# Prefetch of the first four `zm` weight tiles during the first block's RMS statistics, with their low parts split on VectorE

A Trainium2 kernel in Tile, reviewed for correctness before it was run.

## The reference

~~~python
import math
import jax, jax.numpy as jnp
from jax import lax
import numpy as np
D_MODEL = 1024
BATCH = 1
SEQ = 2048
DEPTH = 1
N_META = 16
D_SSD = D_MODEL
SSD_HEAD_DIM = 64
SSD_HEADS = D_SSD // SSD_HEAD_DIM
SSD_GROUPS = 4
SSD_STATE = 128
SSD_CONV_K = 4
SSD_CHUNK = 128
SSD_CONV_DIM = D_SSD + 2 * SSD_GROUPS * SSD_STATE
GLA_HEADS = 4
GLA_DK = D_MODEL // 2
GLA_DV = D_MODEL
GLA_HEAD_K = GLA_DK // GLA_HEADS
GLA_HEAD_V = GLA_DV // GLA_HEADS
GLA_GATE_RANK = 16
GLA_GATE_TEMP = 16.0
GLA_CHUNK = 64
N_BRANCH = 2
D_BRANCH = D_MODEL
IN_WIDTHS = (
    D_SSD,
    SSD_CONV_DIM,
    SSD_HEADS,
    GLA_DK,
    GLA_DK,
    GLA_DV,
    GLA_DV,
    GLA_GATE_RANK,
    N_BRANCH * D_MODEL,
)
N_IN = sum(IN_WIDTHS)
EPS = 1e-6
kernel_name = "hybrid_ssd_gla_gated_merge"
def rmsnorm(x, w):
    xf = x.astype(jnp.float32)
    y = xf * lax.rsqrt(jnp.mean(xf * xf, axis=-1, keepdims=True) + EPS)
    return (y * w).astype(x.dtype)
def split_cols(t, widths):
    out, start = [], 0
    for w in widths:
        out.append(t[..., start:start + w])
        start += w
    return out
def causal_depthwise_conv(x, w, b):
    k = w.shape[0]
    out = lax.conv_general_dilated(
        x, w[:, None, :].astype(x.dtype), window_strides=(1,), padding=[(k - 1, 0)],
        dimension_numbers=('NWC', 'WIO', 'NWC'), feature_group_count=x.shape[-1])
    return out + b
def ssd_chunked(x, dt, a, bmat, cmat, chunk, state0):
    b, l, h, p = x.shape
    n = bmat.shape[-1]
    nc = l // chunk
    xc = x.reshape(b, nc, chunk, h, p)
    bc = bmat.reshape(b, nc, chunk, h, n)
    cc = cmat.reshape(b, nc, chunk, h, n)
    dtc = dt.reshape(b, nc, chunk, h)
    da = (dt * a.astype(jnp.float32)).reshape(b, nc, chunk, h).transpose(0, 3, 1, 2)
    da_cum = jnp.cumsum(da, axis=-1)
    causal = jnp.tril(jnp.ones((chunk, chunk), dtype=bool))
    seg = da_cum[..., :, None] - da_cum[..., None, :]
    decay = jnp.exp(jnp.where(causal, seg, -jnp.inf))
    scores = jnp.einsum('bzthn,bzshn->bhzts', cc, bc)
    y_diag = jnp.einsum('bhzts,bzsh,bzshp->bzthp', scores * decay, dtc, xc)
    decay_to_end = jnp.exp(da_cum[..., -1:] - da_cum)
    states = jnp.einsum('bzshn,bhzs,bzsh,bzshp->bzhpn', bc, decay_to_end, dtc, xc)
    chunk_decay = jnp.exp(da_cum[..., -1])
    def step(s, inp):
        st, dec = inp
        return dec[..., None, None] * s + st, s
    final, prev = lax.scan(step, state0,
                           (states.transpose(1, 0, 2, 3, 4), chunk_decay.transpose(2, 0, 1)))
    prev = prev.transpose(1, 0, 2, 3, 4)
    y_off = jnp.einsum('bzthn,bzhpn,bhzt->bzthp', cc, prev, jnp.exp(da_cum))
    return (y_diag + y_off).reshape(b, l, h, p), final
def gla_chunked(q, k, v, log_a, chunk, state0):
    b, l, h, dk = q.shape
    nc = l // chunk
    def to_chunks(t):
        return t.reshape(b, nc, chunk, h, t.shape[-1]).transpose(1, 0, 3, 2, 4)
    qc, kc, vc = to_chunks(q), to_chunks(k), to_chunks(v)
    gc = jnp.cumsum(to_chunks(log_a).astype(jnp.float32), axis=3)
    causal = jnp.tril(jnp.ones((chunk, chunk), dtype=bool))[:, :, None]
    def step(s, inp):
        qi, ki, vi, gi = inp
        o_inter = jnp.einsum('bhtk,bhkv->bhtv', qi * jnp.exp(gi), s)
        rel = gi[:, :, :, None, :] - gi[:, :, None, :, :]
        rel = jnp.exp(jnp.where(causal, rel, -jnp.inf))
        att = jnp.einsum('bhtk,bhsk,bhtsk->bhts', qi, ki, rel)
        o_intra = jnp.einsum('bhts,bhsv->bhtv', att, vi)
        g_last = gi[:, :, -1]
        k_dec = ki * jnp.exp(g_last[:, :, None, :] - gi)
        s_new = jnp.exp(g_last)[..., None] * s + jnp.einsum('bhsk,bhsv->bhkv', k_dec, vi)
        return s_new, o_inter + o_intra
    final, o = lax.scan(step, state0, (qc, kc, vc, gc))
    return o.transpose(1, 0, 3, 2, 4).reshape(b, l, h, vc.shape[-1]), final
def hybrid_layer(hres, norm_w, w_in, conv_w, conv_b, dt_bias, a_log, d_skip, ssd_norm_w,
                 gla_gate_w2, gla_gate_b, gla_norm_w, w_branch, w_out):
    b, l, _ = hres.shape
    m = N_META
    u = rmsnorm(hres, norm_w)
    proj = jnp.einsum('bld,dn->bln', u, w_in)
    z, xbc, dt_raw, q, k, v, g_gla, a_lr, merge_g = split_cols(proj, IN_WIDTHS)
    xbc = jax.nn.silu(causal_depthwise_conv(xbc, conv_w, conv_b))
    xs, bm, cm = split_cols(xbc, (D_SSD, SSD_GROUPS * SSD_STATE, SSD_GROUPS * SSD_STATE))
    xs = xs.reshape(b, l, SSD_HEADS, SSD_HEAD_DIM)
    rep = SSD_HEADS // SSD_GROUPS
    bm = jnp.repeat(bm.reshape(b, l, SSD_GROUPS, SSD_STATE), rep, axis=2)
    cm = jnp.repeat(cm.reshape(b, l, SSD_GROUPS, SSD_STATE), rep, axis=2)
    dt = jax.nn.softplus((dt_raw + dt_bias).astype(jnp.float32))
    a = -jnp.exp(a_log.astype(jnp.float32))
    s0 = jnp.zeros((b, SSD_HEADS, SSD_HEAD_DIM, SSD_STATE), jnp.float32)
    y_m, s_m = ssd_chunked(xs[:, :m], dt[:, :m], a, bm[:, :m], cm[:, :m], N_META, s0)
    y_r, _ = ssd_chunked(xs[:, m:], dt[:, m:], a, bm[:, m:], cm[:, m:], SSD_CHUNK, s_m)
    y = jnp.concatenate([y_m, y_r], axis=1) + d_skip[:, None] * xs
    y = y.reshape(b, l, D_SSD) * jax.nn.silu(z)
    y_ssd = rmsnorm(y.reshape(b, l, SSD_GROUPS, D_SSD // SSD_GROUPS),
                    ssd_norm_w.reshape(SSD_GROUPS, -1)).reshape(b, l, D_SSD)
    q = q.reshape(b, l, GLA_HEADS, GLA_HEAD_K) * (GLA_HEAD_K ** -0.5)
    k = k.reshape(b, l, GLA_HEADS, GLA_HEAD_K)
    v = v.reshape(b, l, GLA_HEADS, GLA_HEAD_V)
    gate_logit = jnp.einsum('blr,rk->blk', a_lr, gla_gate_w2) + gla_gate_b
    log_a = (jax.nn.log_sigmoid(gate_logit.astype(jnp.float32)) / GLA_GATE_TEMP)
    log_a = log_a.reshape(b, l, GLA_HEADS, GLA_HEAD_K)
    st0 = jnp.zeros((b, GLA_HEADS, GLA_HEAD_K, GLA_HEAD_V), jnp.float32)
    o_m, st_m = gla_chunked(q[:, :m], k[:, :m], v[:, :m], log_a[:, :m], N_META, st0)
    o_r, _ = gla_chunked(q[:, m:], k[:, m:], v[:, m:], log_a[:, m:], GLA_CHUNK, st_m)
    o = rmsnorm(jnp.concatenate([o_m, o_r], axis=1), gla_norm_w)
    y_gla = o.reshape(b, l, GLA_DV) * jax.nn.silu(g_gla)
    branches = jnp.stack([y_ssd.astype(y_gla.dtype), y_gla], axis=2)
    branch_proj = jnp.einsum('blnc,ncd->blnd', branches, w_branch)
    gates = jax.nn.sigmoid(merge_g.reshape(b, l, N_BRANCH, D_MODEL))
    merged = jnp.sum(gates * branch_proj, axis=2)
    return hres + jnp.einsum('bld,de->ble', merged, w_out)
def setup_inputs(seed: int = 0) -> dict:
    key = jax.random.key(seed)
    ks = jax.random.split(key, 16)
    f32 = jnp.float32
    nrm = jax.random.normal
    x = nrm(ks[0], (BATCH, SEQ, D_MODEL), f32)
    meta_tokens = nrm(ks[1], (N_META, D_MODEL), f32)
    norm_w = 1.0 + 0.02 * nrm(ks[2], (DEPTH, D_MODEL), f32)
    w_in = nrm(ks[3], (DEPTH, D_MODEL, N_IN), f32) * D_MODEL ** -0.5
    conv_w = nrm(ks[4], (DEPTH, SSD_CONV_K, SSD_CONV_DIM), f32) * SSD_CONV_K ** -0.5
    conv_b = 0.02 * nrm(ks[5], (DEPTH, SSD_CONV_DIM), f32)
    dt_init = jnp.exp(jax.random.uniform(ks[6], (DEPTH, SSD_HEADS), f32,
                                         minval=math.log(1e-3), maxval=math.log(1e-1)))
    dt_bias = dt_init + jnp.log(-jnp.expm1(-dt_init))
    a_log = jnp.log(jax.random.uniform(ks[7], (DEPTH, SSD_HEADS), f32, minval=1.0, maxval=16.0))
    d_skip = 1.0 + 0.1 * nrm(ks[8], (DEPTH, SSD_HEADS), f32)
    ssd_norm_w = 1.0 + 0.02 * nrm(ks[9], (DEPTH, D_SSD), f32)
    gla_gate_w2 = nrm(ks[10], (DEPTH, GLA_GATE_RANK, GLA_DK), f32) * GLA_GATE_RANK ** -0.5
    gla_gate_b = 0.5 * nrm(ks[11], (DEPTH, GLA_DK), f32)
    gla_norm_w = 1.0 + 0.02 * nrm(ks[12], (DEPTH, GLA_HEAD_V), f32)
    w_branch = nrm(ks[13], (DEPTH, N_BRANCH, D_BRANCH, D_MODEL), f32) * D_BRANCH ** -0.5
    w_out = nrm(ks[14], (DEPTH, D_MODEL, D_MODEL), f32) * D_MODEL ** -0.5
    final_norm_w = 1.0 + 0.02 * nrm(ks[15], (D_MODEL,), f32)
    return {"x": x, "meta_tokens": meta_tokens, "norm_w": norm_w, "w_in": w_in,
            "conv_w": conv_w, "conv_b": conv_b, "dt_bias": dt_bias, "a_log": a_log,
            "d_skip": d_skip, "ssd_norm_w": ssd_norm_w, "gla_gate_w2": gla_gate_w2,
            "gla_gate_b": gla_gate_b, "gla_norm_w": gla_norm_w, "w_branch": w_branch,
            "w_out": w_out, "final_norm_w": final_norm_w}
def reference(x, meta_tokens, norm_w, w_in, conv_w, conv_b, dt_bias, a_log, d_skip, ssd_norm_w,
              gla_gate_w2, gla_gate_b, gla_norm_w, w_branch, w_out, final_norm_w):
    b = x.shape[0]
    meta = jnp.broadcast_to(meta_tokens.astype(x.dtype)[None], (b, N_META, D_MODEL))
    h = jnp.concatenate([meta, x], axis=1)
    for i in range(DEPTH):
        h = hybrid_layer(h, norm_w[i], w_in[i], conv_w[i], conv_b[i], dt_bias[i], a_log[i],
                         d_skip[i], ssd_norm_w[i], gla_gate_w2[i], gla_gate_b[i], gla_norm_w[i],
                         w_branch[i], w_out[i])
    return rmsnorm(h, final_norm_w)[:, N_META:]
_drawn_inputs = setup_inputs
def setup_inputs(seed=0):
    import zlib
    import numpy as np
    out = dict(_drawn_inputs(seed))
    spreads = {}
    factors = {'norm_w': 3.013,
     'conv_b': 19.448,
     'ssd_norm_w': 200.0,
     'gla_norm_w': 106.192,
     'final_norm_w': 23.433,
     'd_skip': 62.073}
    for name, (base, spread) in spreads.items():
        noise = np.random.default_rng([zlib.crc32(name.encode()), seed]).standard_normal(out[name].shape)
        drawn = base * np.exp(spread * noise) if base else spread * noise
        out[name] = __import__('jax').numpy.asarray(drawn.astype(out[name].dtype))
    for name, factor in factors.items():
        out[name] = (out[name] * factor).astype(out[name].dtype)
    return out
~~~

## The kernel before

This version passed the check below.

Parts that the change does not touch are left out, as marked.

~~~python
from contextlib import ExitStack, nullcontext
import concourse.bass as bass
import concourse.tile as tile
from concourse import mybir
from concourse._compat import with_exitstack
F32 = mybir.dt.float32
F32R = mybir.dt.float32r
BF16 = mybir.dt.bfloat16
U8 = mybir.dt.uint8
AF = mybir.ActivationFunctionType
ALU = mybir.AluOpType
P = 128
D = 1024
KT = 8
META = 16
BLK = 512
NCH = BLK // P
SG = 4
GH = 4
NH = 16
EPS = 1e-6
NWR = 4
NSQ = 5
NT4 = 5
NACT = 8
NC1 = 6
SPINS = (24, 8, 10)
LEVELS = (64, 32, 16, 8, 4, 2)
NMSK = len(LEVELS) + 1
QSCALE = 128.0 ** -0.5
ITEMP = 1.0 / 16.0
T_SSD = 0
T_GLA = 16
T_GATE = 32
@with_exitstack
def trunk_kernel(ctx: ExitStack, tc: tile.TileContext, xm, xmt, w_feat, w_tok, w_zm, w_br, w_o,
# ... lines 37 to 41 left out
    def mk(pool, shape, dt, tag, **kw):
        cnt[0] += 1
        return pool.tile(shape, dt, tag=tag, name=f"{tag}_{cnt[0]}", **kw)
    base = ctx.enter_context(tc.tile_pool(name="base", bufs=1))
    wdram = ctx.enter_context(tc.tile_pool(name="wdram", bufs=1, space=bass.MemoryType.DRAM))
    dpool = ctx.enter_context(tc.tile_pool(name="dpool", bufs=2, space=bass.MemoryType.DRAM))
    mhalf = base.tile([P, 4], F32, name="mhalf")
    cst = base.tile([P, 4, P], F32, name="cst")
    hgw = base.tile([P, 2], F32, name="hgw")
    end_ot = base.tile([P, NCH, 256], F32, name="end_ot")
    end_gs = [base.tile([P, BLK], F32, name=f"end_g{j}") for j in range(2)]
    nc.vector.memset(mhalf, -0.5)
    def left(name):
        return wdram.tile([P, BLK], F32, tag=name, name=name, bufs=1)
    u_left = [[left(f"u_{b}_{kt}") for kt in range(KT)] for b in range(nblk)]
    y_left = [[[left(f"y{n}_{b}_{kt}") for kt in range(KT)] for b in range(nblk)] for n in range(2)]
    HB = BLK // 2
    UNIT = 2 * BLK
    nsb = seq // UNIT
    def make_sums(pool, tag, nb, braw, sums, j, c, store):
# ... lines 62 to 67 left out
        for o, x, y in ((b11, b12, b11), (b12, b22, b12), (b22, b22, b11), (b21, b21, b22)):
            (nc.vector if store is None else nc.gpsimd).tensor_tensor(o, x, y, op=ALU.subtract)
        if store is None:
            for dst, src in zip(sums, pair):
                late_store(dst[j][:, :, cs], src, 2)
            return
        yield
        yield
        for dst, src in zip(sums, pair):
            store.dma_start(dst[j][:, :, cs], src)
    stores, step_no = {}, [0]
    def late_store(dst, src, lag=1):
        stores.setdefault(step_no[0] + lag, []).append((dst, src))
    def new_sums(name):
        return [[wdram.tile([P, 2, BLK], F32, tag=f"{name}_t{i}_{j}", name=f"{name}_t{i}_{j}", bufs=1)
# ... lines 83 to 95 left out
        b = 2 * s + 2
        if b < nblk:
            beside.update({(b, 0): ("b", 0, s), (b, 4): ("b", 1, s)})
        else:
            late += [("b", 0, s), ("b", 1, s)]
        if 0 < s:
            beside[b - 1, 0] = ("g", s)
    first = ExitStack()
    early = first.enter_context(tc.tile_pool(name="early", bufs=2))
    upool = first.enter_context(tc.tile_pool(name="upool", bufs=2))
    wpool = first.enter_context(tc.tile_pool(name="wpool", bufs=3))
    bpool = first.enter_context(tc.tile_pool(name="bpool", bufs=1))
    wk = first.enter_context(tc.tile_pool(name="wk", bufs=2))
    sm = first.enter_context(tc.tile_pool(name="sm", bufs=4))
    const = first.enter_context(tc.tile_pool(name="const", bufs=1))
    pj = first.enter_context(tc.tile_pool(name="pj", bufs=3, space=bass.MemoryType.PSUM))
    pt = first.enter_context(tc.tile_pool(name="pt", bufs=3, space=bass.MemoryType.PSUM))
    pc = first.enter_context(tc.tile_pool(name="pc", bufs=2, space=bass.MemoryType.PSUM))
    def bank(pool, tag):
        return mk(pool, [P, 512], F32, tag)
    ident = cst[:, 0, :]
    tri = cst[:, 1, :]
    tris = cst[:, 2:4, :]
    pv = const.tile([P, 118], F32, name="pv")
    norm_w = pv[:, 0:8]
    conv_w = pv[:, 8:72].rearrange("p (t k) -> p t k", k=4)
    conv_b = pv[:, 72:88]
    ssd_w = pv[:, 88:96]
    gla_w = pv[:, 96:98]
    gate_b = pv[:, 98:102]
    d_skip = pv[:, 102:118]
    ones_r = const.tile([P, P], F32R, name="ones_r")
    ones = ones_r.bitcast(F32)
    ones_t = mk(wk, [P, P], F32, "bt")
    nc.vector.memset(ones_t, 1.0)
    nc.scalar.activation(ones_r, ones_t, AF.Copy)
    spin_bank = mk(pc, [P, 512], F32, "pc")
    def spin(n):
        for _ in range(n):
            nc.tensor.matmul(spin_bank[:, :P], ones_t, ones_t, start=True, stop=True)
    s_ssd = const.tile([P, SG, 256], F32, name="s_ssd")
    s_gla = const.tile([P, GH, 256], F32, name="s_gla")
    tails = const.tile([P, 16, 3], F32, name="tails")
    nc.vector.memset(tails, 0.0)
    kept, unsaved = {}, []
    def load_w(key, src):
        n = src.shape[-1]
        raw = None if key in kept else mk(early, [P, 512], F32, "wr", bufs=NWR)[:, :n]
        hl = mk(wpool, [P, 2, 512], F32R, "whl", bufs=4)[:, :, :n]
        if raw is None:
            nc.sync.dma_start(hl.bitcast(F32), kept[key])
        else:
            save(2)
            nc.sync.dma_start(raw, src)
            if u_stores and len(kept) > 2:
                nc.sync.dma_start(*u_stores.pop(0))
            nc.scalar.activation(hl[:, 0], raw, AF.Copy)
            nc.gpsimd.tensor_tensor(hl[:, 1], raw, hl[:, 0].bitcast(F32), op=ALU.subtract)
            kept[key] = wdram.tile([P, 2, n], F32, tag="k_" + key, name="k_" + key, bufs=1)
            unsaved.append((kept[key], hl.bitcast(F32)))
        return hl[:, 0], hl[:, 1]
    def save(n):
        while len(unsaved) > n:
            nc.sync.dma_start(*unsaved.pop(0))
    def accum(ps, stat, mov, first, last, **kw):
        (sh, sl), (mh, ml) = stat, mov
        nc.tensor.matmul(ps, sh, mh, start=first, stop=False, **kw)
        nc.tensor.matmul(ps, sh, ml, start=False, stop=False, **kw)
        nc.tensor.matmul(ps, sl, mh, start=False, stop=last, **kw)
    def proj_feat(key, src, segs, moving, halves=range(2), pss=None):
        pss = pss or [bank(pj, "pj") for _ in segs]
        for half in halves:
            h, lo = load_w(f"{key}_{half}", src[:, half * 512:(half + 1) * 512])
            for k4 in range(4):
                kt = half * 4 + k4
                cs = slice(k4 * P, (k4 + 1) * P)
                for ps, (a, n) in zip(pss, segs):
                    accum(ps[:, :n], (h[:, cs], lo[:, cs]), moving(kt, a, n), kt == 0, kt == KT - 1)
        return pss
    def proj_tok(key, src, u, starts, banks, width=256, per=2, sub=None, both=None):
        nq = KT // per
        opened = set()
        for q0 in range(0, nq, 2):
            if q0 == nq // 2:
                yield
            ws = [load_w(f"{key}_{q}", src[:, q * per * width:(q + 1) * per * width]) for q in (q0, q0 + 1)]
            for i, ((bk, ps), a) in enumerate(zip(banks, starts)):
                c0 = sub if sub is not None and i >= NCH else 0
                for k2 in range(2 * per):
                    kt = q0 * per + k2
                    h, lo = ws[k2 // per]
                    cs = slice(k2 % per * width + c0, (k2 % per + 1) * width)
                    if both is not None and i >= NCH:
                        for part in (h, lo):
                            nc.tensor.matmul(ps[:2 * META], both[:, kt], part[:, cs], start=kt == 0 and part is h,
                                             stop=kt == KT - 1 and part is lo)
                        continue
                    accum(ps[:, c0:width], tuple(t[:, kt, a:a + P] for t in u),
                          (h[:, cs], lo[:, cs]), bk not in opened, kt == KT - 1, skip_group_check=True)
                    opened.add(bk)
    def halves_of(pool, tag):
        bks = [bank(pool, tag) for _ in range(2)]
        return bks, [(i // 2, bks[i // 2][:, i % 2 * 256:(i % 2 + 1) * 256]) for i in range(4)]
    def rstd_of(ssq, n, scale):
        r = mk(sm, [P, 4], F32, "rstd")
        nc.vector.tensor_scalar(r[:, :n], ssq, scale, EPS, op0=ALU.mult, op1=ALU.add)
        nc.gpsimd.tensor_tensor(r[:, :n], r[:, :n], mhalf[:, :n], op=ALU.pow)
        return r
    def split(h, lo, src):
        nc.scalar.activation(h, src, AF.Copy)
        nc.vector.tensor_tensor(lo, src, h.bitcast(F32), op=ALU.subtract)
    u_stores = []
    def u_pair(tt):
        pair = mk(upool, [P, 2, KT * (META + BLK)], F32R, "u")[:, :, :KT * tt]
        return [pair[:, i].rearrange("p (k t) -> p k t", k=KT) for i in range(2)]
    def scale_u(kt, xk, rbc):
        nc.vector.scalar_tensor_tensor(xk, xk, norm_w[:, kt:kt + 1], rbc, op0=ALU.mult, op1=ALU.mult)
    def to_u(b, kt, xk, uh, ul):
        m0 = 0 if b else META
        nc.scalar.activation(uh[:, kt, :m0 + BLK], xk, AF.Copy)
        if b:
            nc.scalar.dma_start(u_left[b][kt], xk[:, m0:])
        else:
            u_stores.append((u_left[b][kt], xk[:, m0:]))
        nc.vector.tensor_tensor(ul[:, kt, :m0 + BLK], xk, uh[:, kt, :m0 + BLK].bitcast(F32), op=ALU.subtract)
    def first_u():
        tt = META + BLK
        uh, ul = u_pair(tt)
        xs = []
        for kt in range(KT):
            xs.append(mk(wk, [P, META + BLK], F32, "act", bufs=NACT))
            (nc.scalar if kt % 2 else nc.sync).dma_start(xs[kt], xmt[:, kt, :tt])
        nc.sync.dma_start(cst[:, :2], cf32[:, :2])
        nc.sync.dma_start(pv, pvec)
        sq = [mk(wk, [P, 2, META + BLK], F32, "tok4", bufs=NT4) for _ in range(KT // 2)]
        total = sq[0][:, 0]
        rest = sq[-1][:, 1]
        for kt in range(KT):
            nc.scalar.activation(sq[kt // 2][:, kt % 2], xs[kt], AF.Square)
            if 0 < kt < KT - 1:
                nc.vector.tensor_tensor(total, total, sq[kt // 2][:, kt % 2], op=ALU.add)
        at = [META + c * P for c in range(NCH)] + [0]
        n = len(at)
        ps = bank(pt, "pt")
        spin(SPINS[0])
        for part in (total, rest):
            for i, a in enumerate(at):
                nc.tensor.matmul(ps[:, 2 * i:2 * i + 2], part[:, a:a + P], ones[:, :2],
                                 start=part is total and i == 0, stop=part is rest, skip_group_check=True)
        spin(SPINS[1])
        r = mk(sm, [P, n], F32, "rs5", bufs=1)
        nc.vector.tensor_scalar(r, ps[:, :2 * n].rearrange("p (i two) -> p i two", two=2)[:, :, 0], 1.0 / D, EPS,
                                op0=ALU.mult, op1=ALU.add)
        nc.gpsimd.tensor_tensor(r, r, mhalf[:, 0:1].to_broadcast([P, n]), op=ALU.pow)
        rb, rm = bank(pt, "pt"), bank(pt, "pt")
        for c in range(NCH):
            nc.tensor.matmul(rb[:, c * P:(c + 1) * P], r[:, c:c + 1].to_broadcast([P, P]), ident,
                             start=True, stop=True)
        nc.tensor.matmul(rm[:, :META], r[:META, NCH:].to_broadcast([META, P]), ident[:META, :META],
                         start=True, stop=True)
        spin(SPINS[2])
        scale_u(0, xs[0][:, META:], rb)
        scale_u(0, xs[0][:, :META], rm[:, :META])
        rbc = mk(early, [P, 3 + META + BLK], F32, "cin")[:, :tt]
        nc.scalar.activation(rbc[:, META:], rb, AF.Copy)
        nc.scalar.activation(rbc[:, :META], rm[:, :META], AF.Copy)
        for kt in range(KT):
            if kt + 1 < KT:
                scale_u(kt + 1, xs[kt + 1], rbc)
            to_u(0, kt, xs[kt], uh, ul)
        return uh, ul
    def load_u(b):
        row0 = META + b * BLK
        uh, ul = u_pair(BLK)
        def fetch(src):
            xt = mk(early, [P, META + BLK], F32, "acc", bufs=4)[:, :BLK]
            nc.sync.dma_start(xt, src)
            return xt
        def fetch_rows(c):
            r0 = row0 + c * P
            return [fetch(xm[r0:r0 + P, i * BLK:(i + 1) * BLK]) for i in range(2)]
        def rows_rstd(xts, n):
            ss = mk(sm, [P, 1], F32, "ss")
            s2 = mk(sm, [P, 2], F32, "ss2")
            for i, xt in enumerate(xts):
                nc.scalar.activation(xt, xt, AF.Square, accum_out=s2[:, i:i + 1])
            nc.vector.tensor_tensor(ss, s2[:, 0:1], s2[:, 1:2], op=ALU.add)
            r = mk(sm, [P, 1], F32, "rs1")
            nc.vector.tensor_scalar(r[:n], ss[:n], 1.0 / D, EPS, op0=ALU.mult, op1=ALU.add)
            nc.gpsimd.tensor_tensor(r[:n], r[:n], mhalf[:n, 0:1], op=ALU.pow)
            return r
        rs = []
        rows = fetch_rows(0)
        yield
        for c in range(NCH):
            got, rows = rows, fetch_rows(c + 1) if c + 1 < NCH else None
            rs.append(rows_rstd(got, P))
            yield
        rb = bank(pt, "pt")
        for c in range(NCH):
# ... lines 296 to 300 left out
        for kt in range(KT):
            if kt + 2 < KT:
                cols.append(fetch(xmt[:, kt + 2, row0:row0 + BLK]))
            xk = cols[kt]
            scale_u(kt, xk, rbc)
# ... lines 306 to 311 left out
    with tc.manual_schedule(engines={mybir.EngineType.Activation, mybir.EngineType.DVE,
# ... lines 313 to 315 left out
        hv = const.tile([P, 2, NH], F32, name="hv")
        nc.sync.dma_start(hv, hvec)
        hcw = const.tile([P, 16, 4], F32, name="hcw")
        nc.vector.tensor_scalar(hcw, conv_w, 0.5, None, op0=ALU.mult)
        hcb = const.tile([P, 16], F32, name="hcb")
        nc.vector.tensor_scalar(hcb, conv_b, 0.5, None, op0=ALU.mult)
        hsw = const.tile([P, 8], F32, name="hsw")
        nc.vector.tensor_scalar(hsw, ssd_w, 0.5, None, op0=ALU.mult)
        nc.vector.tensor_scalar(hgw, gla_w, 0.5, None, op0=ALU.mult)
        nega = const.tile([P, NH], F32, name="nega")
        nc.scalar.activation(nega, hv[:, 1], AF.Exp)
        nc.vector.tensor_scalar(nega, nega, -1.0, None, op0=ALU.mult)
        w2r = mk(early, [P, META + BLK], F32, "acc", bufs=4)[:48, :512]
        for i in range(3):
            nc.sync.dma_start(w2r[16 * i:16 * i + 16, :], gw2)
        w2 = const.tile([48, 512], F32R, name="w2")
        nc.scalar.activation(w2, w2r, AF.Copy)
        nc.vector.tensor_tensor(w2[32:48], w2r[32:48], w2[32:48].bitcast(F32), op=ALU.subtract)
        msk = const.tile([P, NMSK, P], U8, name="msk")
        mstg = mk(wk, [P, D], F32, "tok4", bufs=NT4)[:, :NMSK * P]
# ... lines 336 to 339 left out
    def new_block(b, u):
# ... lines 341 to 353 left out
        o.g_all = mk(bpool, [P, GH, META + BLK], F32, "g_all")
        o.both = None
        if o.m0:
            o.both = mk(early, [P, KT, 2 * META], F32R, "both", bufs=1)
            for i in range(2):
                nc.gpsimd.tensor_copy(o.both[:, :, i * META:(i + 1) * META], u[i][:, :, :META].bitcast(F32))
        o.alr = mk(bpool, [P, 5, 48], F32, "alr")
        o.mov = lambda kt, a, n: tuple(t[:, kt, a:a + n] for t in u)
        return o
    def dt_chain(o, psd):
# ... lines 364 to 376 left out
        w1 = t80("dw")
        nc.vector.tensor_scalar(w1, e, 1.0, None, op0=ALU.add)
        ln = t80("dl")
        nc.scalar.activation(ln, w1, AF.Ln)
        nc.vector.scalar_tensor_tensor(e, w1, 1.0, e, op0=ALU.subtract, op1=ALU.subtract)
        nc.vector.tensor_tensor(ln, ln, e, op=ALU.subtract)
        dt = tkd[:, :nck]
        nc.vector.scalar_tensor_tensor(dt, x, 0.0, ln, op0=ALU.max, op1=ALU.add)
# ... lines 385 to 388 left out
        nc.vector.tensor_copy(tkc[:, :nck].rearrange("p c h -> p (c h)"), ps[:, :nck * NH])
        nc.vector.tensor_scalar(o.ntc[:, :nck], tkc[:, :nck], -1.0, None, op0=ALU.mult)
        ps = bank(pt, "pt")
        if m0:
# ... lines 393 to 396 left out
        nc.scalar.activation(dec[:, :nck], psv, AF.Exp)
        nc.vector.tensor_tensor(wde[:, :nck], psv, tkc[:, :nck], op=ALU.subtract)
        nc.vector.tensor_scalar(wde[:, :nck], wde[:, :nck], 0.0, None, op0=ALU.min)
        nc.scalar.activation(wde[:, :nck], wde[:, :nck], AF.Exp)
        nc.vector.tensor_tensor(wde[:, :nck], wde[:, :nck], dt, op=ALU.mult)
# ... lines 402 to 409 left out
    def gates(o):
        m0, tt, chunks, g_all = o.m0, o.tt, o.chunks, o.g_all
        ast = mk(wk, [P, META + BLK], F32R, "act", bufs=NACT)[:48, :tt]
        for a, n in ([(0, META), (m0, BLK)] if m0 else [(0, BLK)]):
# ... lines 414 to 418 left out
            nc.vector.tensor_tensor(ast[:32, a:a + n], ps[:32, :n], ast[:32, a:a + n].bitcast(F32),
                                    op=ALU.subtract)
            nc.scalar.activation(ast[:16, a:a + n], ps[:16, :n], AF.Copy)
        yield
        for h2 in range(0, GH, 2):
# ... lines 424 to 437 left out
            for h in (h2, h2 + 1):
                nc.vector.tensor_tensor(gmt[:, h % 2, :tt], gmt[:, h % 2, :tt], g_all[:, h, :tt], op=ALU.subtract)
                for a, n in chunks:
                    nc.vector.tensor_tensor_scan(g_all[:, h, a:a + n], ones[:, :n], gmt[:, h % 2, a:a + n], 0.0,
                                                 op0=ALU.mult, op1=ALU.add)
                yield
    def ssd_proj(o, g):
# ... lines 445 to 447 left out
        if g == 0:
            pss = [bank(*pl) for pl in [(pj, "pj")] * 3 + [(pt, "pt")] + ([(pc, "pc")] if m0 else [])]
            yield from proj_tok("zm", w_zm, o.u, o.starts + [0] * o.ci0, list(enumerate(pss)), 288, 1, 256)
            begin(dt_chain(o, pss[NCH:] + pss[:NCH]))
            done = [(ps[:, :256], zs[:, c]) for c, ps in enumerate(pss[:NCH])]
# ... lines 453 to 460 left out
        for j in range(4):
# ... lines 462 to 466 left out
            for ps, (a, n) in zip(pss, o.segs_all):
                nc.scalar.activation(cin[:, 3 + a:3 + a + n], ps[:, :n], AF.Copy)
                nc.scalar.activation(acc[:, a:a + n], ps[:, :n], AF.Identity, scale=hcw[:, ti, 3:4],
                                     bias=hcb[:, ti:ti + 1])
            nc.gpsimd.tensor_copy(tails[:, ti, :], cin[:, tt:tt + 3])
            for k in range(3):
                nc.vector.scalar_tensor_tensor(acc, cin[:, k:k + tt], hcw[:, ti, k:k + 1], acc,
# ... lines 474 to 476 left out
            nc.vector.scalar_tensor_tensor(f[:, :tt], f[:, :tt], 1.0, acc, op0=ALU.add, op1=ALU.mult)
            feats.append(f)
            yield
        begin(ssd_scan(o, g, feats, zs))
# ... lines 481 to 484 left out
    def ssd_scan(o, g, feats, zs):
# ... lines 486 to 518 left out
        def before(c):
            a = m0 + c * P
            ci = ci0 + c
            if c + 2 < NCH:
                fetch_cb(o, g, c + 2)
            cb = cbs.pop((g, c))
            ps = bank(pt, "pt")
            for j, f in enumerate((x0, x1, bf)):
# ... lines 527 to 543 left out
        def after(c):
            a = m0 + c * P
            ci = ci0 + c
            xdt, xw, bt, dm = held.pop(c)
            py = bank(pc, "pc")
            for h in range(4):
                nc.tensor.matmul(py[:, h * 64:(h + 1) * 64], dm[:, h], xdt[:, h], start=True, stop=True)
            nc.tensor.matmul(py[:, 256:512], cf[:, a:a + P], s_ssd[:, g], start=True, stop=True)
            if c < NCH - 1 or o.b < nblk - 1:
                pst = bank(pc, "pc")
                nc.tensor.matmul(pst[:, :256], bt, xw.rearrange("p a c -> p (a c)"), start=True, stop=True)
                sv = s_ssd[:, g].rearrange("p (h c) -> p h c", c=64)
                nc.gpsimd.tensor_tensor(sv, sv, hb(dec[:, ci, hs], P), op=ALU.mult)
                nc.vector.tensor_tensor(s_ssd[:, g], s_ssd[:, g], pst[:, :256], op=ALU.add)
            yo = mk(wk, [P, 4, 64], F32, "c1", bufs=NC1)
# ... lines 559 to 598 left out
    def gla_values(o, h):
        m0 = o.m0
        vh = mk(wk, [P, NCH, 256], F32R, "tok4", bufs=NT4)
        vl = mk(wk, [P, NCH, 256], F32R, "tok4", bufs=NT4)
        vm = None
        pss, places = halves_of(pj, "pj")
        if m0:
            vm = mk(wk, [P, 256], F32, "c1", bufs=NC1)[:2 * META]
            pv5 = bank(pt, "pt")
            places.append((2, pv5[:, :256]))
        yield from proj_tok(f"v{h}", w_tok[SG + h], o.u, o.starts + [0] * o.ci0, places, both=o.both)
        if m0:
# ... lines 611 to 614 left out
    def gla_gates(o, h, gs):
        t0 = T_GLA + 4 * h
        end = o.b == nblk - 1 and h == GH - 1
        for j in range(2):
            pss = None
            for halves in ((0,), (1,)) if end and j else (range(2),):
                if pss:
# ... lines 622 to 626 left out
            nc.vector.scalar_tensor_tensor(gg, gg, 1.0, ps, op0=ALU.add, op1=ALU.mult)
            gs.append(gg)
            yield
    def gla_proj(o, h):
        got = {"gs": []}
        keys = yield from gla_keys(o, h)
        last = o.b == nblk - 1
        if last and h == GH - 1:
            begin(gla_scan(o, h, *keys, got))
            yield
            got["v"] = yield from gla_values(o, h)
            yield
            yield from gla_gates(o, h - 1, held_gates.pop())
            yield from gla_gates(o, h, got["gs"])
        else:
            yield
            got["v"] = yield from gla_values(o, h)
            if last and h == GH - 2:
                begin(gla_scan(o, h, *keys, got))
                held_gates.append(got["gs"])
                yield
            else:
                yield
                yield from gla_gates(o, h, got["gs"])
                begin(gla_scan(o, h, *keys, got))
    held_gates = []
    def gla_scan(o, h, qs, kf, got):
        m0, tt = o.m0, o.tt
        gf = o.g_all[:, h, :tt]
# ... lines 656 to 676 left out
        def level_in(half):
# ... lines 678 to 686 left out
            nc.vector.tensor_tensor(
                ex.rearrange("p (b s) -> p b s", s=2 * half), gr.rearrange("p (b s) -> p b s", s=2 * half),
                view(gr)[:, :, 0, half - 1:half].to_broadcast([P, nb, 2 * half]), op=ALU.subtract)
            nc.scalar.activation(ev[:, :, 0], ev[:, :, 0], AF.Exp, scale=-ITEMP)
            nc.scalar.activation(ev[:, :, 1], ev[:, :, 1], AF.Exp, scale=ITEMP)
# ... lines 692 to 696 left out
        def level_out(half):
            kq = kqs.pop(half)
            ps = bank(pc, "pc")
            for r in range(2):
# ... lines 701 to 727 left out
        if m0:
            ps = bank(pc, "pc")
            nc.tensor.matmul(ps[:, :256], btm[:2 * META], got["v"][1], start=True, stop=True)
            nc.vector.tensor_copy(s_gla[:, h], ps[:, :256])
        level_out(32)
# ... lines 733 to 742 left out
        for i in range(2):
            eo = pn[:, :, :, 1 - i]
            nc.vector.tensor_tensor(eo, halves(gr)[:, :, i, :, 1], halves(gr)[:, :, i, :, 0], op=ALU.subtract)
        nc.scalar.activation(pn, pn, AF.Exp, scale=ITEMP)
        for i in range(2):
# ... lines 748 to 752 left out
        parts = []
        for src, n, tg, nb in ((pn.rearrange("p r b o -> p (r b o)"), 256, "c1", NC1), (pd, BLK, "sq", NSQ)):
            hl = [mk(wk, [P, n], F32R, tg, bufs=nb) for _ in range(2)]
            split(*hl, src)
            parts.append((hl, n))
        yield
        level_out(2)
        sums_ = []
        for hl, n in parts:
            ps = bank(pt, "pt")
            for i in range(2):
                nc.tensor.matmul(ps[:, :n], ones_r, hl[i], start=i == 0, stop=i == 1)
            sums_.append(ps)
        nc.vector.copy_predicated(xa, msk[:, len(LEVELS)].unsqueeze(1).to_broadcast([P, 2, P]),
                                  sums_[0][:, :256].rearrange("p (r t) -> p r t", t=P))
# ... lines 768 to 786 left out
        for c in range(NCH):
            more = c < NCH - 1 or o.b < nblk - 1
            po = bank(pc, "pc")
            vc = [t[:, c] for t in got["v"][0]]
            if more:
                accum(po[:, 256:], [t[:, c] for t in kdt], vc, True, True)
# ... lines 793 to 809 left out
        yield
        gla_turn(ot, got["gs"], pt, "pt")
        yield
        for j in range(2):
            nc.scalar.dma_start(y_left[1][o.b][2 * h + j], got["gs"][j])
    def gla_turn(ot, gs, pool, tag):
        for j in range(2):
# ... lines 817 to 821 left out
    def begin(gen):
        begun.append(gen)
    def step():
        running.extend(begun)
        begun.clear()
        for gen in list(running):
            if next(gen, running) is running:
                running.remove(gen)
    def beside_unit(key):
        for j in range(4):
            for c in range(2):
                yield from make_sums(early, "wr", NWR, *sums[key], j, c, nc.sync)
    with tc.manual_schedule(engines={mybir.EngineType.PE, mybir.EngineType.SP}):
        for b in range(nblk):
# ... lines 836 to 850 left out
    def pool2(name, bufs, **kw):
        return second.enter_context(tc.tile_pool(name=name, bufs=bufs, reuse_waits="tile", **kw))
# ... lines 853 to 869 left out
    m_left = [[wdram.tile([P, 4, BLK], F32, tag=f"m_{b}_{j}", name=f"m_{b}_{j}", bufs=1) for j in range(2)]
              for b in range(nblk)]
    USES = {2: (0, 0), 5: (1, 1), 4: (1, 0), 3: (0, 1)}
    store = late_store
    added = {}
    def store_due(i):
        for k in sorted(k for k in stores if k <= i):
            for dst, src in stores.pop(k):
                nc.gpsimd.dma_start(dst, src)
        for k in sorted(k for k in added if k <= i):
            for dst, src in added.pop(k):
                nc.gpsimd.dma_start(dst, src, accum_op=ALU.add)
    class Stage:
        def __init__(self, name, key, npairs, araw, use, fetch=None, ahead=0):
            self.name, self.npairs, self.araw, self.use = name, npairs, araw, use
            self.fetch, self.ahead = fetch, ahead
            self.braw, self.sums = sums[key]
            self.b, self.braws, self.a, self.ps, self.snap = {}, {}, {}, {}, {}
        def load_b(self, p, j):
            src = {1: lambda j: self.braw(j, 0), 2: lambda j: self.braw(4 + j, 0), 3: lambda j: self.braw(4 + j, 1),
                   4: lambda j: self.sums[1][j][:, 1], 5: lambda j: self.sums[0][j][:, 1],
                   6: lambda j: self.sums[1][j][:, 0], 7: lambda j: self.sums[0][j][:, 0]}[p]
            raw = self.braws[p, j] = raw_b()
            nc.sync.dma_start(raw, src(j))
        def prep_b(self, p, j):
            raw = self.braws[p, j]
            t = mk(bp1 if p == 1 else bpl, [P, 2, BLK], F32R, f"b{p}")
            nc.scalar.activation(t[:, 0], raw, AF.Copy)
            nc.vector.tensor_tensor(t[:, 1], raw, t[:, 0].bitcast(F32), op=ALU.subtract)
            self.b[p, j] = t
        def load_a(self, n):
            def raw(i, j):
                t = mk(rpl, [P, 4, P], F32, "ar")
                nc.sync.dma_start(t, self.araw(n, i, j))
                return t
            if n not in self.a:
                self.a[n] = raw(0, 0), raw(0, 1), raw(1, 0)
                return
            (a11, a12, a21), a22 = self.a[n], raw(1, 1)
            s1, s2, s4 = [mk(spl2, [P, 4, P], F32, "as") for _ in range(3)]
            nc.vector.tensor_tensor(s1, a21, a22, op=ALU.add)
            nc.vector.tensor_tensor(s2, s1, a11, op=ALU.subtract)
            nc.vector.tensor_tensor(a21, a11, a21, op=ALU.subtract)
            nc.vector.tensor_tensor(s4, a12, s2, op=ALU.subtract)
            self.a[n] = {1: a11, 2: a12, 3: s4, 4: a22, 5: s1, 6: s2, 7: a21}
        def prep_a(self, n, p):
            src = self.a[n][p]
            t = mk(apl, [P, 2, 4, P], F32R, "a")
            nc.scalar.activation(t[:, 0], src, AF.Copy)
            nc.vector.tensor_tensor(t[:, 1], src, t[:, 0].bitcast(F32), op=ALU.subtract)
            self.a[n][p] = t
        def product(self, n, p):
            key, pool = {1: ("a", pa), 6: ("a", pa), 5: ("a", pa), 3: ("a", pa), 2: ("c", pc2),
                         7: ("b", pb), 4: ("b", pb)}[p]
            if p in (1, 2, 7):
                self.ps[n, key] = bank(pool, "ps" + key)
            ps = self.ps[n, key]
            a = self.a[n][p]
            for j in range(4):
# ... lines 929 to 939 left out
    def total(ps, snap):
        if snap is None:
            return ps
        nc.vector.tensor_tensor(snap, snap, ps, op=ALU.add)
        return snap
    def gate_stage(s):
        def use(n, i, t, ps, snap):
            x = total(ps, snap)
            th = io() if snap is None else snap
            nc.scalar.activation(th, x, AF.Tanh, scale=0.5)
            store(g_left[2 * s + t][2 * n + i], th)
# ... lines 951 to 953 left out
    def branch_stage(s, nb):
        got = {}
        def fetch(n, i, t):
            d, b = 2 * n + i, 2 * s + t
            got[n, i, t] = io()
            nc.sync.dma_start(got[n, i, t], g_left[b][nb * 8 + d])
        def use(n, i, t, ps, snap):
            d, b = 2 * n + i, 2 * s + t
            th = got.pop((n, i, t))
            x = total(ps, snap)
            nc.vector.scalar_tensor_tensor(th, th, 1.0, x, op0=ALU.add, op1=ALU.mult)
            if nb == 0:
                store(m_left[b][d // 4][:, d % 4], th)
            else:
                added.setdefault(step_no[0] + 2, []).append((m_left[b][d // 4][:, d % 4], th))
        return Stage(f"br{nb}{s}", ("b", nb, s), 4,
                     lambda n, i, j: w_br[nb * 8 + 2 * n + i, :, j * BLK:(j + 1) * BLK].rearrange(
                         "p (k c) -> p k c", c=P), use, fetch, 3)
    def out_stage():
# ... lines 973 to 977 left out
        def use(n, i, t, ps, snap):
# ... lines 979 to 987 left out
            if (n, i, 1 - t) in done:
                while len(fns) < 2:
                    fns.append(mk(npl, [P, BLK], F32, "br"))
                    nc.sync.dma_start(fns[-1], fnw[:, (len(fns) - 1) * BLK:len(fns) * BLK].to_broadcast([P, BLK]))
                q = ssq[n, i]
                nc.vector.tensor_tensor(q[:, 0:1], q[:, 0:1], q[:, 1:2], op=ALU.add)
                nc.vector.tensor_scalar(q[:, 0:1], q[:, 0:1], 1.0 / D, EPS, op0=ALU.mult, op1=ALU.add)
                nc.gpsimd.tensor_tensor(q[:, 0:1], q[:, 0:1], mhalf[:, 0:1], op=ALU.pow)
                for hf in range(2):
                    o = res[n, i, hf]
# ... lines 998 to 1003 left out
    for s in range(nsb):
        stages += [gate_stage(s), branch_stage(s, 0), branch_stage(s, 1)]
    stages.append(out_stage())
    PS = (1, 2, 6, 7, 5, 3, 4)
    order, begins = [], []
    for st in stages:
        begins.append(len(order))
        for n in range(0, st.npairs, 2):
            order += [(st, n + i, p) for p in PS for i in range(2)]
    AHEAD, LOAD = 5, 7.5
    todo = {}
    def at(pos, fn):
        pos = max(pos, -1)
        todo.setdefault(int(pos // 1), []).append((pos, len(todo), fn))
    for j in range(4):
        at(-1, lambda j=j: stages[0].load_b(1, j))
# ... lines 1020 to 1036 left out
    spots = [g + 9 + 5 * k for g in begun_at for k in range(8)]
    late_sums = [make_sums(opl, "io", 8, *sums[key], j, c, None) for key in late for j in range(4) for c in range(2)]
    for pos, gen in zip(spots, late_sums):
        for k in range(2):
            at(pos + 2 * k, lambda gen=gen: next(gen, None))
    def run(i):
        for _, _, fn in sorted(todo.get(i, []), key=lambda e: e[0]):
            fn()
    with tc.manual_schedule(engines={mybir.EngineType.PE, mybir.EngineType.SP}):
        run(-1)
        for i, (st, n, p) in enumerate(order):
            step_no[0] = i
            st.product(n, p)
            if i == 1:
                gla_turn(end_ot, end_gs, pb, "psb")
                for j in range(2):
                    nc.gpsimd.dma_start(y_left[1][nblk - 1][2 * (GH - 1) + j], end_gs[j])
            store_due(i)
            run(i)
        store_due(len(order) + 9)
def _layout(inputs):
# ... lines 1058 to 1075 left out
    feat += [cols(o_m, 2048)]
    w_zm = tiles(np.concatenate([cols(o_z, 256), cols(o_dt, 16), cols(o_a, 16)], axis=1), 288)[0]
    w_feat = tiles(np.concatenate(feat, axis=1), P)
    w_tok = tiles(np.concatenate([cols(o_z, 1024), cols(o_v, 1024)], axis=1), 256)
# ... lines 1080 to 1084 left out
    cf32[:, 0] = np.eye(P)
    cf32[:, 1] = idx[None, :] >= idx[:, None]
    row, col = idx[:, None], idx[None, :]
    cf32[:, 2] = col > row
    cf32[:, 3] = col < row
# ... lines 1090 to 1102 left out
    cb_t = cb.reshape(16, P)[order].T
    d_skip = np.broadcast_to(np.asarray(inputs["d_skip"])[0][None], (P, NH))
    pvec = np.concatenate([pcol(np.asarray(inputs["norm_w"])[0]), cw_t, cb_t,
                           pcol(np.asarray(inputs["ssd_norm_w"])[0]), pcol(np.asarray(inputs["gla_norm_w"])[0]),
                           pcol(np.asarray(inputs["gla_gate_b"])[0]), d_skip], axis=1)
    hvec = np.stack([np.asarray(inputs["dt_bias"])[0], np.asarray(inputs["a_log"])[0]])
    hvec = np.broadcast_to(hvec[None], (P, 2, NH))
    xmt = np.ascontiguousarray(xm.T.reshape(KT, P, -1).transpose(1, 0, 2))
    return {"xm": xm, "xmt": xmt, "w_feat": w_feat, "w_tok": w_tok, "w_zm": w_zm, "w_br": w_br, "w_o": w_o, "cf32": cf32, "cmsk": cmsk.reshape(P, -1),
            "pvec": pvec, "fnw": np.asarray(inputs["final_norm_w"])[None], "hvec": hvec,
            "gw2": np.asarray(inputs["gla_gate_w2"])[0]}
def kernel(**inputs):
# ... lines 1115 to 1119 left out
    for name, a in _layout(inputs).items():
        a = _np.ascontiguousarray(a)
        arrays[f"in_{name}"] = a
        args.append(nc.dram_tensor(f"in_{name}", a.shape, mybir.dt.from_np(a.dtype), kind="ExternalInput").ap())
    shape = inputs["x"].shape
    args.append(nc.dram_tensor("out_h", shape[1:], F32, kind="ExternalOutput").ap())
# ... lines 1126 to 1130 left out
~~~

## The change

The first block's projection weights `zm_0` to `zm_3` are loaded and rounded to their high parts while the row statistics in `first_u` are still being computed, so TensorE finds them ready when `proj_tok` starts. The low parts are collected in `lows` and issued on VectorE after the `pow` for `r`, which keeps GpSimd free for that `pow` and keeps the statistics chain short. `early_w` hands the finished pairs to the later `load_w` calls, and every other load keeps its old path.

~~~diff
--- before.py
+++ after.py
@@ -137,9 +137,12 @@
     s_gla = const.tile([P, GH, 256], F32, name="s_gla")
     tails = const.tile([P, 16, 3], F32, name="tails")
     nc.vector.memset(tails, 0.0)
     kept, unsaved = {}, []
-    def load_w(key, src):
+    early_w = {}
+    def load_w(key, src, low=None):
+        if key in early_w:
+            return early_w.pop(key)
         n = src.shape[-1]
         raw = None if key in kept else mk(early, [P, 512], F32, "wr", bufs=NWR)[:, :n]
         hl = mk(wpool, [P, 2, 512], F32R, "whl", bufs=4)[:, :, :n]
         if raw is None:
@@ -149,9 +152,15 @@
             nc.sync.dma_start(raw, src)
             if u_stores and len(kept) > 2:
                 nc.sync.dma_start(*u_stores.pop(0))
             nc.scalar.activation(hl[:, 0], raw, AF.Copy)
-            nc.gpsimd.tensor_tensor(hl[:, 1], raw, hl[:, 0].bitcast(F32), op=ALU.subtract)
+            def low_part():
+                (nc.gpsimd if low is None else nc.vector).tensor_tensor(hl[:, 1], raw, hl[:, 0].bitcast(F32),
+                                                                        op=ALU.subtract)
+            if low is None:
+                low_part()
+            else:
+                low.append(low_part)
             kept[key] = wdram.tile([P, 2, n], F32, tag="k_" + key, name="k_" + key, bufs=1)
             unsaved.append((kept[key], hl.bitcast(F32)))
         return hl[:, 0], hl[:, 1]
     def save(n):
@@ -233,8 +242,12 @@
         for kt in range(KT):
             nc.scalar.activation(sq[kt // 2][:, kt % 2], xs[kt], AF.Square)
             if 0 < kt < KT - 1:
                 nc.vector.tensor_tensor(total, total, sq[kt // 2][:, kt % 2], op=ALU.add)
+        lows, got = [], {}
+        for q in range(4):
+            got[f"zm_{q}"] = load_w(f"zm_{q}", w_zm[:, q * 288:(q + 1) * 288], lows)
+        early_w.update(got)
         at = [META + c * P for c in range(NCH)] + [0]
         n = len(at)
         ps = bank(pt, "pt")
         spin(SPINS[0])
@@ -246,8 +259,10 @@
         r = mk(sm, [P, n], F32, "rs5", bufs=1)
         nc.vector.tensor_scalar(r, ps[:, :2 * n].rearrange("p (i two) -> p i two", two=2)[:, :, 0], 1.0 / D, EPS,
                                 op0=ALU.mult, op1=ALU.add)
         nc.gpsimd.tensor_tensor(r, r, mhalf[:, 0:1].to_broadcast([P, n]), op=ALU.pow)
+        for low_part in lows:
+            low_part()
         rb, rm = bank(pt, "pt"), bank(pt, "pt")
         for c in range(NCH):
             nc.tensor.matmul(rb[:, c * P:(c + 1) * P], r[:, c:c + 1].to_broadcast([P, P]), ident,
                              start=True, stop=True)
~~~

## The check

The check is the build for the chip, then a run in the instruction-level simulator with its race detector on. The run must end, and the outputs must be finite and agree with the reference within bounds. The ways it can end:

A. it passes
B. a data race: two accesses to the same memory (SBUF, PSUM or DRAM) that nothing orders, a PSUM bank conflict among them
C. a semaphore race: a wait that different increments can meet, or an increment or clear that is not ordered with a wait and can change what the wait sees
D. deadlock or hang: instructions wait on each other for ever, whether the build finds the cycle, the simulator stops, or the run times out
E. NaN or inf turns up in an output or on the way
F. wrong values: finite, but they differ from the reference by more than the check allows
G. a read of memory that was never written or still holds another tile's data, or an access out of bounds
H. the build refuses the kernel: no space, an operand or instruction that the hardware rules do not allow, or a check of the builder such as low-precision accumulation
I. the chip stops the program with an error

## The review, before the run

**Least trusted place: the save queue inside `load_w`.** Before the change, both halves of `hl` were issued before `unsaved.append((kept[key], hl.bitcast(F32)))`. Any entry in `unsaved` was therefore a fully written tile. With `low` given, `hl[:, 1]` is written only when `low_part()` runs, but the append still happens at once.

`load_w` calls `save(2)` before each raw load, and `save` pops while `len(unsaved) > n`. The four prefetches go as follows:
- q=0: `unsaved` holds 0, nothing is saved, then it holds 1.
- q=1: it holds 1, nothing is saved, then 2.
- q=2: it holds 2, and 2 > 2 is false, then 3.
- q=3: it holds 3, and 3 > 2 is true. `nc.sync.dma_start(*unsaved.pop(0))` issues the store of `zm_0`.

At that point the `zm_0` tile has only `hl[:, 0]`, from `nc.scalar.activation(hl[:, 0], raw, AF.Copy)`. Its `low_part` is still in `lows`. It is issued after the loop, the statistics matmuls and the `pow`.

The stored operand is all of `[P, 2, 288]`, so the DMA reads 288 columns on 128 partitions that nothing has written. Dependencies follow the order in which the code issues accesses. The later VectorE write becomes a write-after-read that waits for this DMA, so it cannot repair the read.

`zm_0` is the first `whl` tile of `wpool`, and no earlier tile of that pool has used the slot. The bytes are therefore never-written memory, which the simulator holds as NaN. If the read itself were tolerated, `kept["zm_0"]` would carry NaN low parts into DRAM. A later block with `key in kept` would reload them with `nc.sync.dma_start(hl.bitcast(F32), kept[key])` and feed them to `accum`. With seq 2048 and BLK 512 there are four blocks, so that reload happens.

Only `zm_0` is hit. `zm_1` to `zm_3` remain in `unsaved` after the loop. The next `save` comes with a later `load_w`, after all four `low_part` calls.

**Slots.** `wr` has `NWR = 4` and `whl` has `bufs=4`, and the prefetch takes exactly four of each. `zm_4` needs the first `whl` slot, whose last readers are the `zm_0` matmuls at `q0 == 0`. Those are issued before the `q0 == 4` loads, so there is no cycle. A different `load_w` ahead of `proj_tok("zm", ...)` would be dangerous, but the visible part of `ssd_proj` puts `zm` first for `g == 0`. The omitted driver lines leave a small doubt.

**Queue order.** SP waits for the ScalarE copy of `zm_0` before the store. That copy follows the squares, whose inputs were requested earlier. No wait points backwards.

**Keys and shapes.** `w_zm[:, q * 288:(q + 1) * 288]` matches `per * width` = 1 × 288 in `proj_tok`. The keys `zm_0` to `zm_3` match `f"{key}_{q}"`. `early_w.pop` returns `(hl[:, 0], hl[:, 1])` as before.

**Closures.** `low_part` is defined afresh in each call and binds that call's `hl` and `raw`. An empty `lows` list is not `None`, so the deferred branch is taken.

**Block 0 use.** All `low_part` calls are issued before any `zm` matmul, so block 0's own operands are correct.

**Other stores.** `u_stores` is empty during the prefetch because `to_u` runs later, so `if u_stores and len(kept) > 2` does nothing.

**PSUM and numerics.** No bank or start flag changes. The subtraction is the same fp32 operation on VectorE, with both inputs in SBUF starting at partition 0.

What remains open is whether the fault is reported as the unwritten read itself or as the NaN it carries.

A 2%, B 1%, C 1%, D 4%, E 17%, F 3%, G 69%, H 2%, I 1%.

Forecast: G

## The result

The version read memory that it had not written, or went out of bounds.

~~~text
RuntimeError: Attempt to read data for sbuf tensor whl_17_301 (id: 32) accessed memory that's partially uninitialized
~~~

## The repair

A later version passed the same check. Against the failing version:

~~~diff
--- before.py
+++ after.py
@@ -150,24 +150,24 @@
         else:
             save(2)
             nc.sync.dma_start(raw, src)
             if u_stores and len(kept) > 2:
                 nc.sync.dma_start(*u_stores.pop(0))
             nc.scalar.activation(hl[:, 0], raw, AF.Copy)
             def low_part():
                 (nc.gpsimd if low is None else nc.vector).tensor_tensor(hl[:, 1], raw, hl[:, 0].bitcast(F32),
                                                                         op=ALU.subtract)
+                unsaved.append((kept[key], hl.bitcast(F32)))
+            kept[key] = wdram.tile([P, 2, n], F32, tag="k_" + key, name="k_" + key, bufs=1)
             if low is None:
                 low_part()
             else:
                 low.append(low_part)
-            kept[key] = wdram.tile([P, 2, n], F32, tag="k_" + key, name="k_" + key, bufs=1)
-            unsaved.append((kept[key], hl.bitcast(F32)))
         return hl[:, 0], hl[:, 1]
     def save(n):
         while len(unsaved) > n:
             nc.sync.dma_start(*unsaved.pop(0))
     def accum(ps, stat, mov, first, last, **kw):
         (sh, sl), (mh, ml) = stat, mov
         nc.tensor.matmul(ps, sh, mh, start=first, stop=False, **kw)
         nc.tensor.matmul(ps, sh, ml, start=False, stop=False, **kw)
         nc.tensor.matmul(ps, sl, mh, start=False, stop=last, **kw)
~~~

## Which parts matter

Each of these was run through the same check:

- only the part of the repair at lines 159 to 159 (from `if low is None:`) of the failing version: read memory that it had not written, or went out of bounds, as before
- only the part of the repair at lines 163 to 164 (from `kept[key] = wdram.tile([P, 2, n], F32, tag="k_" + key, name="k_" + key`) of the failing version: produced NaN or inf ("NonfiniteError: u_0_0_69 has 32768 nan elements, 100%")

## Why

The fault is one of order inside `load_w`. The line `unsaved.append((kept[key], hl.bitcast(F32)))` still ran at load time, while the write of `hl[:, 1]` had moved into `low_part`. With a `low` list given, `low.append(low_part)` only stores the closure. The four closures are called in `first_u` after the `pow` for `r`.

An entry in `unsaved` is a promise that the whole `[P, 2, n]` tile may be stored. Each raw load first calls `save(2)`, which pops while `len(unsaved) > n`. In the four prefetch trips the length before `save(2)` is 0, 1, 2 and 3. The fourth trip pops the first entry, so a DMA of both halves of the `zm_0` tile is issued. Only `nc.scalar.activation(hl[:, 0], raw, AF.Copy)` has written to that tile. Half of the bytes read, 288 columns on 128 partitions, has no earlier write in the code. The VectorE write comes later and can only be ordered after the DMA.

The message fits: "partially uninitialized" describes one half written and one not. The tile number fits too, if `mk` counts from zero and nothing in the left-out lines calls it earlier. `ones_t` is then 1, `spin_bank` 2, the `u` pair 3, the eight `act` tiles 4 to 11, the four `tok4` tiles 12 to 15, the first `wr` 16 and the first `whl` 17. That is `zm_0`, and the error names `whl_17_301`.

The repair moves the append into `low_part`, after the subtraction. During the prefetch `unsaved` stays empty, so no store can be issued for a half-written tile. The four entries arrive once both halves have been written in code order. The next `save(2)` then stores `zm_0` and `zm_1`. This is a cure: the stored copy, which later blocks reload through `kept[key]`, now holds the real low part.

Creating `kept[key]` before `low_part` can be called is needed because the moved append reads it, and on the ordinary path `low_part()` runs at once.

The runs of parts show that both halves of the repair are needed. With only the insertion, the old append still queued the tile early, and the read failed as before. With only the deletion of the old two lines, the unwritten read was no longer the reported failure, but in the code shown nothing is then put into `kept` or `unsaved`. The test `if u_stores and len(kept) > 2` could then never hold, so the `u_left` stores of block 0 were not issued there. The report of `u_0_0_69` with every one of 32768 elements NaN agrees with that: 128 × 256 is half of a `[P, BLK]` tile of `u_left`. This NaN comes from the incomplete repair and not from the original fault.

The prefetch itself, `early_w`, and the move of the subtraction to VectorE are not at fault, since the repaired version keeps all three and passes.

The lines that read `u_left` are left out, so the route to the NaN report is inferred. The suffix 301 and the id 32 are not derived here.

## On a chip

Yes, going by the code: the store would copy whatever bytes lay in the low half of the `zm_0` tile into `kept["zm_0"]`, and later blocks would reload them as the weight's low part, giving wrong values of unknown size. Block 0 would still use correct operands, because its `low_part` calls come before its `zm` matmuls. No chip run is shown.

## The review in hindsight

The review found the cause and chose the right letter. The deciding step was counting the length of `unsaved` trip by trip against `save(2)`: "q=3: it holds 3, and 3 > 2 is true." That identified the one early store and the one tile it would hit, before any later matmul or reload had to be considered.

Two further steps held up. It noted that the VectorE write becomes a write-after-read behind the DMA and so cannot repair it. It also reasoned that `zm_0` is the first `whl` tile, so its low half was never written and did not belong to an earlier tile. The tool's "partially uninitialized" on `whl_17_301` agrees.

The 17% on E was for the read being tolerated and NaN surfacing later; the simulator objected to the read itself. No real flaw is visible in the steps that carried the forecast.

## What to carry to other kernels

When a write is deferred into a closure or list, look for every place that publishes the buffer as complete, such as a save queue or a cache entry, and check that no read through it can be issued before the write is. Count the queue's length against its drain threshold over each trip: here a threshold of 2 with four prefetches drained exactly one entry too early. Before removing a registration, check what else depends on it, since here the size of `kept` also gates the `u_stores` drain.
